# A change to a kernel

A Trainium2 kernel in raw Bass. Each change is traced through the code before it is run; then its result is given, and at the end why.

## The inputs

From the reference program:

~~~python
D_MODEL = 1024
BATCH = 1
SEQ = 256
DEPTH = 1
HEAD_DIM = 64
DIL_PAIRS = ((128, 1), (512, 4), (2048, 16))
DIL_HEADS_PER_GROUP = 4
DIL_HEADS = DIL_HEADS_PER_GROUP * len(DIL_PAIRS)
DIL_WIDTH = DIL_HEADS * HEAD_DIM
DIL_OUT_WIDTH = DIL_HEADS_PER_GROUP * HEAD_DIM
SWA_WINDOW = 128
SWA_Q_HEADS = 8
SWA_KV_HEADS = 2
SWA_Q_WIDTH = SWA_Q_HEADS * HEAD_DIM
SWA_KV_WIDTH = SWA_KV_HEADS * HEAD_DIM
ROPE_THETA = 500000.0
ROPE_DIM = HEAD_DIM // 4
D_FF = 4 * D_MODEL
BLOCK = 128
EPS = 1e-6
NEG = -1e30
IN_SIZES = (DIL_WIDTH, DIL_WIDTH, DIL_WIDTH, SWA_Q_WIDTH, SWA_KV_WIDTH, SWA_KV_WIDTH, D_MODEL, D_MODEL)
IN_WIDTH = sum(IN_SIZES)
DEPTH_2 = 2
MIX_WIDTH = D_MODEL
DIFF_WIDTH = MIX_WIDTH // 2
DIFF_HEADS = DIFF_WIDTH // (2 * HEAD_DIM)
SWA_WIDTH = MIX_WIDTH - DIFF_WIDTH
SWA_Q_HEADS_2 = SWA_WIDTH // HEAD_DIM
SWA_GROUP = SWA_Q_HEADS_2 // SWA_KV_HEADS
WINDOW = 128
D_FF_2 = ((8 * D_MODEL // 3 + 127) // 128) * 128
ROPE_THETA_2 = 10000.0
LN_EPS = 1e-5
def setup_inputs(seed=0):
    out = dict(first_inputs(seed))
    for name, value in second_inputs(seed + 1).items():
        if name != "x":
            out[name + "_2"] = value
    return out
def setup_inputs(seed=0):
    import zlib
    import numpy as np
    out = dict(_drawn_inputs(seed))
    spreads = {}
    factors = {'ln1_g': 8.0,
     'q_norm_a': 8.0,
     'k_norm_a': 8.0,
     'q_norm_b': 8.0,
     'k_norm_b': 8.0,
     'sinks': 64.0,
     'ln2_g': 9.488,
     'diff_lambda_2': 2.891,
     'diff_subln_g_2': 8.0,
     'swa_sink_2': 64.0}
    for name, (base, spread) in spreads.items():
        noise = np.random.default_rng([zlib.crc32(name.encode()), seed]).standard_normal(out[name].shape)
        drawn = base * np.exp(spread * noise) if base else spread * noise
        out[name] = __import__('jax').numpy.asarray(drawn.astype(out[name].dtype))
    for name, factor in factors.items():
        out[name] = (out[name] * factor).astype(out[name].dtype)
    return out
~~~

## The kernel

This version passes the check below. Parts that the changes do not touch are left out, as marked.

~~~python
import math
from contextlib import ExitStack
import numpy as np
import concourse.bass as bass
from concourse import mybir
P = 128
TOK = 256
TT = TOK // P
DM = 1024
KD = DM // P
HD = 64
N1 = 5120
# ... lines 13 to 15 left out
OA_W = DIL_SLOTS * HD
# ... lines 17 to 21 left out
KV = 2
# ... lines 23 to 35 left out
BW = 512
# ... lines 37 to 105 left out
def build(nc, x, positions, ln1_g, w_in, q_norm_a, k_norm_a, q_norm_b, k_norm_b, sinks, w_branch_a,
# ... lines 107 to 120 left out
    x_r = x[0].rearrange("(t p) n -> p t n", p=P)
    out_r = out[0].rearrange("(t p) n -> p t n", p=P)
    ctx = ExitStack()
    with ctx:
# ... lines 125 to 128 left out
        def sem(name):
            return ctx.enter_context(nc.semaphore(name))
        KB = 1024
# ... lines 132 to 144 left out
        xres = sb("xres", [P, TT, DM], at=at_xres)
# ... lines 146 to 156 left out
        ptb1 = [sb(f"ptb1_{j}", [P, 3 * TOK], at=at_att + (50 + 3 * j) * KB) for j in range(2)]
        square1 = sb("square1", [P, 2 * DIL_W], at=at_att + 56 * KB)
        oat_hi = sb("oat_hi", [P, TT, TOK], F32R, at=at_att + 56 * KB)
        oat_lo = sb("oat_lo", [P, TT, TOK], F32R, at=at_att + 58 * KB)
        normed = sb("normed", [P, TT, DM], at=at_att)
        squares = sb("squares", [P, TT, DM], at=at_att)
        cent = sb("cent", [P, TT, DM], at=at_att + 16 * KB)
        hid_a = sb("hid_a", [P, TT, BW], at=at_att + 8 * KB)
        hid_b = sb("hid_b", [P, TT, BW], at=at_att + 12 * KB)
        hidden4 = hid_b[:, :, :].rearrange("p j (k n) -> p (j k) n", n=TOK)
        hidden2 = hidden4[:, 2:4, :]
        proj2 = sb("proj2", [P, TT, N2], at=at_att)
        qkt2 = sb("qkt2", [P, QK2_TILES, TOK], at=at_att + 18 * KB)
        ebuf2 = [sb(f"ebuf2_{j}", [P, 2, TOK + 8], at=at_att + 31 * KB + 2112 * j) for j in range(3)]
        ptb2 = [sb(f"ptb2_{j}", [P, 2 * TOK], at=at_att + (38 + 2 * j) * KB) for j in range(2)]
        maps = sb("maps", [P, HALF, TOK], at=at_ln)
        cos2 = sb("cos2", [P, 2, TT, HD], at=at_att + 42 * KB)
        sin2 = sb("sin2", [P, 2, TT, HD], at=at_att + 43 * KB)
        ot_hi = sb("ot_hi", [P, KD, TOK], F32R, at=at_ht)
        ot_lo = sb("ot_lo", [P, KD, TOK], F32R, at=at_spare)
        g_rows = sb("g_rows", [KD, P], at=at_att + 12 * KB)
        where = [little_at]
        def little(name, shape, dt=F32):
            at = where[0]
            where[0] += -(-math.prod(shape[1:]) * (2 if dt == BF16 else 4) // 32) * 32
            assert where[0] <= at_xres
            return sb(name, shape, dt, at)
        mask = little("mask", [P, 6, TOK], BF16)
        ident = little("ident", [P, P])
        dist = little("dist", [P, P], I32)
        dist4 = little("dist4", [P, 2, P], I32)
        gain = little("gain", [P, 4, HD])
        pos_i = little("pos_i", [P, 2, TT], I32)
        pos_f = little("pos_f", [P, 2, TT])
        inv = little("inv", [P, ROPES])
        ang = little("ang", [P, TT, ROPES])
        turns = little("turns", [P, TT, ROPES])
        part = little("part", [P, TT, ROPES])
        cosb = little("cosb", [P, TT, ROPES])
        sinb = little("sinb", [P, TT, ROPES])
        half = little("half", [P, 24])
        ssum = little("ssum", [P, 24])
        rstd = little("rstd", [P, 24])
        sums = little("sums", [P, TT, 2])
        nmean = little("nmean", [P, TT])
        mv = little("mv", [P, TT, 2])
        lrs = little("lrs", [P, TT])
        hrs = little("hrs", [P, TT])
        g_cols = little("g_cols", [P, KD])
        top = little("top", [P, 4, 2])
        ntop = little("ntop", [P, 4, 2])
        nsink = little("nsink", [P, 4, 2])
        scratch = little("scratch", [P, 1])
        esink = little("esink", [P, 4, 2])
        den = little("den", [P, 4, 2])
        rden = little("rden", [P, 4, 2])
        sink1 = little("sink1", [P, 8])
        sink2 = little("sink2", [P, LAYERS, 8])
        neg_sink2 = little("neg_sink2", [P, LAYERS, 8])
        dlam = little("dlam", [P, LAYERS, 4, HD])
        dprod = little("dprod", [P, LAYERS, 2, HD])
        dsum = little("dsum", [P, LAYERS, 2])
        dexp = little("dexp", [P, LAYERS, 2])
        lam = little("lam", [P, LAYERS])
        one_lam = little("one_lam", [P, LAYERS, 2])
        subg = little("subg", [P, LAYERS, 2 * HD])
        dss = little("dss", [P, TT * 4])
        drs = little("drs", [P, TT * 4])
        mixed = proj1[:, :, DM:2 * DM]
        mix_b = proj1[:, :, 2 * DM:3 * DM]
        ps = ctx.enter_context(nc.psum_tensor("ps", [P, 8, BW], F32))
        loaded = [sem(f"loaded{j}") for j in range(len(raw))]
        half_loaded = [sem(f"half_loaded{j}") for j in range(2)]
        half_hi = sem("half_hi")
        half_lo = sem("half_lo")
        g_rows_loaded = sem("g_rows_loaded")
        g_turned = sem("g_turned")
        g_ready = sem("g_ready")
        half_rstd = sem("half_rstd")
        hi_done = sem("hi_done")
# ... lines 237 to 242 stand in the diff
        mask_pool = sem("mask_pool")
        mask_mod = sem("mask_mod")
        consts_set = sem("consts_set")
        ang_ready = sem("ang_ready")
        trig_ready = sem("trig_ready")
        lam_sum = sem("lam_sum")
        lam_exp = sem("lam_exp")
        rms_sum = sem("rms_sum")
        rms_rstd = sem("rms_rstd")
        xt_src = sem("xt_src")
        xt_tr = sem("xt_tr")
        xt_hi_done = sem("xt_hi_done")
        xt_lo_done = sem("xt_lo_done")
        proj_out = sem("proj_out")
        gate_tile = sem("gate_tile")
        gate_half = sem("gate_half")
        head_sq = sem("head_sq")
        head_ss = sem("head_ss")
        head_rstd = sem("head_rstd")
        roped = sem("roped")
        qk_tr = sem("qk_tr")
        qk_out = sem("qk_out")
        s_ready = sem("s_ready")
        top_ready = sem("top_ready")
        e_ready = sem("e_ready")
        esink_ready = sem("esink_ready")
        pt_ready = sem("pt_ready")
        pt_out = sem("pt_out")
        o_ready = sem("o_ready")
        o_out = sem("o_out")
        rope_read = sem("rope_read")
        v_read = sem("v_read")
        dv_tile = sem("dv_tile")
        rope_tile = sem("rope_tile")
        a_ready = sem("a_ready")
        o_act = sem("o_act")
        drs_ready = sem("drs_ready")
        hid_act = sem("hid_act")
        hid_ready = sem("hid_ready")
        hid_tr = sem("hid_tr")
        branch_tile0 = sem("branch_tile0")
        ht_hi_done = sem("ht_hi_done")
        ht_lo_done = sem("ht_lo_done")
        res_ready = sem("res_ready")
        mean_ready = sem("mean_ready")
        var_ready = sem("var_ready")
        lrs_ready = sem("lrs_ready")
        stored = sem("stored")
        up_tile = sem("up_tile")
        up_read = sem("up_read")
        y_done = sem("y_done")
        def load(sp, u, dst, src):
            if EARLIER[u] is not None:
                sp.wait_ge(used, EARLIER[u] + 1)
            sp.dma_start(dst, src).then_inc(loaded[SLOT_OF[u]], 32)
        def rows_of(u, k=4):
            return raw[SLOT_OF[u]][:, :].rearrange("p (k n) -> p k n", k=k)
        def load_first(eng, u):
            eng.dma_start(rows_of(u)[:, 0:2, :], w_in_r[:, 4 * u:4 * u + 2, 0:BW]).then_inc(half_loaded[u], 16)
            eng.dma_start(rows_of(u)[:, 2:4, :], w_in_r[:, 4 * u + 2:4 * u + 4, 0:BW]).then_inc(loaded[SLOT_OF[u]], 32)
        def load_strip(sp, u, w, col):
            for j in range(2):
                load(sp, u + j, rows_of(u + j), w[:, 4 * j:4 * j + 4, col:col + BW])
        def load_rows(sp, u, src):
            load(sp, u, rows_of(u, 2), src)
        def load_columns(sp, u, w, col):
            load(sp, u, rows_of(u, KD), w[:, :, col:col + BW // 2])
        def load_ffn_in(sp, u, w, s):
            if s > 0:
                for c in range(2):
                    load_columns(sp, u + c, w, c * FF2 + s * FFN_H)
                return
            for j in range(2):
                if EARLIER[u + j] is not None:
                    sp.wait_ge(used, EARLIER[u + j] + 1)
                for c in range(2):
                    sp.dma_start(rows_of(u + j)[:, :, c * FFN_H:(c + 1) * FFN_H],
                                 w[:, 4 * j:4 * j + 4, c * FF2 + s * FFN_H:c * FF2 + (s + 1) * FFN_H]
                                 ).then_inc(loaded[SLOT_OF[u + j]], 16)
        def load_window_rows(sp, u, l, col):
            if EARLIER[u] is not None:
                sp.wait_ge(used, EARLIER[u] + 1)
            for r in range(KV):
                row = BW + r * 4 * HD
                sp.dma_start(rows_of(u)[r * HD:(r + 1) * HD, :, :],
                             w_out_2[l, row:row + 4 * HD, col:col + BW].rearrange("(g d) n -> d g n", d=HD)
                             ).then_inc(loaded[SLOT_OF[u]], 16)
        def load_ln(sp, n, l, j):
            if j == 1:
                sp.wait_ge(o_ready, UNITS * (l + 2))
            sp.wait_ge(xt_src, 4 * n + 4)
            sp.dma_start(ln_g[:, :], ln_g_2[l, j, :].partition_broadcast(P)).then_inc(g_loaded, 16)
            sp.dma_start(ln_b[:, :], ln_b_2[l, j, :].partition_broadcast(P)).then_inc(g_loaded, 16)
        def load_ffn(sp, u, f, l, n):
            wi, wo = ffn_in_r[f][l], ffn_out_r[f][l]
            for s in range(FFN_S):
                if f == s == 1:
                    load_ln(sp, n - 2, l, 1)
                load_ffn_in(sp, u + ffn_up(s), wi, s)
                if s > 0:
                    load_rows(sp, u + ffn_down(s - 1), wo[s - 1])
                if s == 2:
                    load_ln(sp, n, l, 2 * f)
            load_rows(sp, u + ffn_down(FFN_S - 1), wo[FFN_S - 1])
# ... lines 347 to 355 stand in the diff
            load_rows(sp, U_BRANCH, wa_r[:, 0:2, :])
            for j in range(2):
                load_rows(sp, U_BRANCH + 1 + j, wb_r[:, 2 * j:2 * j + 2, :])
            for s in range(2):
                load_strip(sp, U_WOUT1 + 2 * s, w_out_r, s * BW)
            sp.dma_start(ln_g[:, :], ln2_g[0, :].partition_broadcast(P)).then_inc(g_loaded, 16)
            for s in range(MLP_S):
                if s == 1:
                    sp.wait_ge(xt_src, 12)
                if s == 0:
                    load_strip(sp, mlp_up(s), w_up_r, s * BW)
                else:
                    for j in range(2):
                        load_columns(sp, mlp_up(s) + j, w_up_r, s * BW + j * BW // 2)
                if s > 0:
                    for j in range(2):
                        load_rows(sp, mlp_down(s - 1) + j, w_down_r[s - 1, :, 2 * j:2 * j + 2, :])
            for j in range(2):
                load_rows(sp, mlp_down(MLP_S - 1) + j, w_down_r[MLP_S - 1, :, 2 * j:2 * j + 2, :])
            for l in range(LAYERS):
                u, n = U_LAYER + L_UNITS * l, XT1 * (l + 1)
                load_ffn(sp, u, 0, l, n)
                load_strip(sp, u + L_PROJ + P_SQ, w_in2_r[l], SQ2)
                load(sp, u + L_PROJ + P_SKV, rows_of(u + L_PROJ + P_SKV, KD), w_in2_r[l][:, :, SK2:SK2 + 2 * KV * HD])
                load_strip(sp, u + L_PROJ + P_DQ, w_in2_r[l], 0)
                load_strip(sp, u + L_PROJ + P_DK, w_in2_r[l], DK2)
                load_strip(sp, u + L_PROJ + P_DV, w_in2_r[l], DV2)
                for h in range(2):
                    load_window_rows(sp, u + L_WOUT + h, l, h * BW)
                for h in range(2):
                    load(sp, u + L_WOUT + 2 + h, rows_of(u + L_WOUT + 2 + h), w_out2_r[l][:, 0:4, h * BW:(h + 1) * BW])
                load_ffn(sp, u + L_FFN2, 1, l, n + 3)
            for t in range(TT):
                for h in range(2):
                    cols = slice(h * BW, (h + 1) * BW)
                    sp.wait_ge(xt_src, 4 * (XT1 + XT1 * LAYERS) + 2 * t + h + 1)
                    sp.dma_start(out_r[:, t, cols], xres[:, t, cols]).then_inc(stored, 16)
            sp.wait_ge(stored, 32 * TT)
        def scaled_hi(act, u, blocks):
            j = SLOT_OF[u]
            for b in blocks:
                cols, k = slice(b * BW, (b + 1) * BW), 4 * (u % 2) + b
                m = act.activation(whi[j][:, cols], raw[j][:, cols], ACT.Copy, scale=g_cols[:, k:k + 1])
            return m
        def scaled_lo(dve, u, blocks):
            j = SLOT_OF[u]
            for b in blocks:
                cols, k = slice(b * BW, (b + 1) * BW), 4 * (u % 2) + b
                m = dve.scalar_tensor_tensor(wlo[j][:, cols], raw[j][:, cols], g_cols[:, k:k + 1],
                                             whi[j][:, cols].bitcast(F32), ALU.mult, ALU.subtract)
            return m
        def half_split_hi(act, u, h):
            act.wait_ge(half_loaded[u] if h == 0 else loaded[SLOT_OF[u]], 16 if h == 0 else 32)
            scaled_hi(act, u, (2 * h, 2 * h + 1)).then_inc(half_hi if h == 0 else hi_done, 1)
        def half_split_lo(dve, u, h):
            dve.wait_ge(half_hi if h == 0 else hi_done, u + 1)
            scaled_lo(dve, u, (2 * h, 2 * h + 1)).then_inc(half_lo if h == 0 else lo_done, 1)
        def split_hi(act, u):
            j = SLOT_OF[u]
            act.wait_ge(loaded[j], 32 * TURN[u])
            if u < U_BRANCH:
                scaled_hi(act, u, range(4)).then_inc(hi_done, 1)
                return
            act.activation(whi[j][:, :], raw[j][:, :], ACT.Copy).then_inc(hi_done, 1)
        def split_lo(dve, u):
            j = SLOT_OF[u]
            dve.wait_ge(hi_done, u + 1)
            if u < U_BRANCH:
                scaled_lo(dve, u, range(4)).then_inc(lo_done, 1)
                return
            dve.tensor_tensor(wlo[j][:, :], raw[j][:, :], whi[j][:, :].bitcast(F32), ALU.subtract).then_inc(lo_done, 1)
        def split_lo_half(dve, u, h):
            j, part = SLOT_OF[u], slice(h * UB // 2, (h + 1) * UB // 2)
            dve.wait_ge(hi_done, u + 1)
            if u < U_BRANCH:
                m = scaled_lo(dve, u, (2 * h, 2 * h + 1))
            else:
                m = dve.tensor_tensor(wlo[j][:, part], raw[j][:, part], whi[j][:, part].bitcast(F32), ALU.subtract)
            if h == 1:
                m.then_inc(lo_done, 1)
# ... lines 436 to 637 left out
            return HALF + i - FIRST_OUT if i >= FIRST_OUT else None
        def layer_out_act(act, l, f):
            act.wait_ge(o_ready, UNITS * (l + 1) + f + 1)
            if f < HALF:
                g, t = window_unit(f)
                m = act.activation(ot_hi[:, 4 + g, t * P:(t + 1) * P], ps[:, 7, 0:P], ACT.Copy)
            else:
                m = act.activation(rope[:, f % 4, 0:2 * HD], ps[:, out_bank(f), 0:P], ACT.Square, accum_out=dss[:, f - HALF:f - HALF + 1])
            m.then_inc(o_act, 1)
        def layer_read_qk(act, l, e, bank, tile, m):
            act.wait_ge(qk_tr, QK1_BANKS + QK2_BANKS * l + e + 1)
            act.activation(qkt2[:, tile:tile + m, :], ps[:, bank, 0:m * TOK].rearrange("p (k n) -> p k n", k=m),
                           ACT.Copy).then_inc(qk_out, 1)
        def read_window_v(act, l, t):
            act.wait_ge(rope_read, 8 * l + 3 + t)
            act.activation(proj2[:, t, SV2:SV2 + KV * HD], ps[:, 6 + t, KV * HD:2 * KV * HD], ACT.Copy).then_inc(v_read, 1)
        def read_diff_v(act, l, u, t):
            if t == 0:
                act.wait_ge(dv_tile, l + 1)
            else:
                act.wait_ge(used, u + L_PROJ + P_ALL)
            act.activation(proj2[:, t, DV2:DV2 + BW], ps[:, t, :], ACT.Copy).then_inc(v_read, 1)
        def heads_act(act, n, t):
            act.wait_ge(xt_tr, 4 * n + 2 * t + 2)
            act.activation(ot_hi[:, 0:4, t * P:(t + 1) * P], ps[:, 2 + t, :].rearrange("p (k n) -> p k n", k=4),
                           ACT.Copy).then_inc(xt_hi_done, 2)
        def head_square(act, i):
            heads, col = NORMS[i]
            if i > 0:
                act.wait_ge(head_ss, i)
            act.drain()
            act.activation(square1[:, 0:heads * HD], proj1[:, i % 2, col:col + heads * HD], ACT.Square).then_inc(head_sq, 1)
        def rms_act(act, i, toks=range(TT)):
            for t in toks:
                if i > 0:
                    act.wait_ge(res_ready, t + 1)
                act.activation(normed[:, t, :], xres[:, t, :], ACT.Square,
                               accum_out=mv[:, t, 1:2]).then_inc(rms_sum, 1)
        def norm_act(act, q, t):
            act.wait_ge(mean_ready, 2 * q + t + 1)
            act.activation(squares[:, t, :], xres[:, t, :], ACT.Square, bias=nmean[:, t:t + 1],
                           accum_out=mv[:, t, 1:2]).then_inc(var_ready, 1)
        def hidden_act(act, g, u, ffn):
            w = FFN_H if ffn else BW
            for t in range(TT):
                act.wait_ge(used, u + 1)
                act.activation(hid_a[:, t, 0:w], ps[:, t, 0:w], ACT.Silu if ffn else ACT.Relu).then_inc(hid_act, 1)
        def ht_act(act, g, ffn):
            k = (FFN_H if ffn else BW) // P
            for t in range(TT):
                act.wait_ge(hid_tr, hid_turns(g) + t + 1)
                act.activation(ht_hi[0][:, 0:k, t * P:(t + 1) * P],
                               ps[:, HID_BANKS[t], 0:k * P].rearrange("p (k n) -> p k n", k=k),
                               ACT.Copy).then_inc(ht_hi_done, 1)
        def gate_act(act, g):
            act.wait_ge(up_read, 2 * up_index(g) + 1)
            act.activation(hid_b[:, 0, :], hid_a[:, 0, :], ACT.Silu).then_inc(hid_act, 2)
        def ffn_act(act, u, g, f, after):
            for j in range(2):
                split_hi(act, u + ffn_up(1) + j)
            act.activation(scratch[:, :], ident[:, 0:1], ACT.Silu)
            hidden_act(act, g, u + ffn_up(0) + 1, True)
            split_hi(act, u + ffn_down(0))
            ht_act(act, g, True)
            for s in range(1, FFN_S - 1):
                split_hi(act, u + ffn_up(s + 1))
                gate_act(act, g + s)
                split_hi(act, u + ffn_up(s + 1) + 1)
                split_hi(act, u + ffn_down(s))
                act.wait_ge(hid_ready, 2 * (g + s) + 2)
                act.activation(ht_hi[s % 2][:, 0:2, :], hidden2, ACT.Copy).then_inc(ht_hi_done, 2)
            e = FFN_S - 1
            split_hi(act, u + ffn_down(e))
            gate_act(act, g + e)
            for v in after[:1]:
                split_hi(act, v)
            for k in range(2):
                act.wait_ge(hid_ready, 2 * (g + e) + k + 1)
                act.activation(ht_hi[e % 2][:, k, :], hidden2[:, k, :], ACT.Copy).then_inc(ht_hi_done, 1)
            for v in after[1:]:
# ... lines 718 to 724 stand in the diff
            xt_act(act, 0, toks=(0,), halves=(1,))
            half_split_hi(act, 0, 1)
            for h in range(2):
                half_split_hi(act, 1, h)
            rms_act(act, 0, (0,))
            xt_act(act, 0, toks=(1,))
            for s in range(S1_SOLID):
                if s != 1:
                    if s > 0:
                        read_proj1(act, s - 1)
                    split_hi(act, 2 * s + 2)
                else:
                    split_hi(act, 2 * s + 2)
                    read_proj1(act, s - 1)
                split_hi(act, 2 * s + 3)
                if s == 0:
                    rms_act(act, 0, (1,))
                if s == 2:
                    act.wait_ge(ang_ready, 1)
                    act.activation(sinb[:, :, :], ang[:, :, :], ACT.Sin)
                    act.activation(cosb[:, :, :], part[:, :, :], ACT.Sin).then_inc(trig_ready, 1)
                    act.wait_ge(lam_sum, 1)
                    act.activation(dexp[:, :, :], dsum[:, :, :], ACT.Exp).then_inc(lam_exp, 1)
                if s in (3, 4):
                    head_square(act, s - 3)
                if s == 6:
                    head_square(act, 2)
            read_gate(act, S1_GATES)
            read_qk(act, range(6))
            reads = gate_reads()
            for i in range(UNITS + 3):
                for strip_tile in reads.get(i, ()):
                    read_gate_tile(act, *strip_tile)
                if i == SQUARES_3:
                    head_square(act, 3)
                if i < UNITS:
                    exps(act, i)
                if 0 <= i - 2 < UNITS:
                    read_pt(act, i - 2)
                if TURN_QB <= i < TURN_QB + 3:
                    read_qk(act, (6 + i - TURN_QB,))
                if i == TURN_OA:
                    branch_a_act(act)
                if i == TURN_OB0:
                    branch_b_act(act, 0)
                if i in STEP_HI:
                    split_hi(act, STEP_HI[i])
            branch_b_act(act, 1)
            split_hi(act, U_WOUT1 + 1)
            xt_act(act, 2, toks=(0,))
            split_hi(act, U_WOUT1 + 2)
            xt_act(act, 2, toks=(1,))
            split_hi(act, U_WOUT1 + 3)
            split_hi(act, mlp_up(0))
            rms_act(act, 1, (0,))
            split_hi(act, mlp_up(0) + 1)
            xt_act(act, 3, toks=(0,))
            rms_act(act, 1, (1,))
            xt_act(act, 3, toks=(1,))
            for j in range(2):
                split_hi(act, mlp_up(1) + j)
            hidden_act(act, 0, mlp_up(0) + 1, False)
            split_hi(act, mlp_down(0))
            ht_act(act, 0, False)
            split_hi(act, mlp_down(0) + 1)
            for s in range(1, MLP_S):
                for j in range(2):
                    if s < MLP_S - 1:
                        split_hi(act, mlp_up(s + 1) + j)
                    act.wait_ge(hid_ready, 2 * s + j + 1)
                    act.activation(ht_hi[s % 2][:, 2 * j:2 * j + 2, :], hidden4[:, 2 * j:2 * j + 2, :],
                                   ACT.Copy).then_inc(ht_hi_done, 1)
                for j in range(2):
                    split_hi(act, mlp_down(s) + j)
            for j in range(2):
                split_hi(act, U_LAYER + j)
            xt_act(act, XT1)
            for l in range(LAYERS):
                u, g, n = U_LAYER + L_UNITS * l, MLP_S + 2 * FFN_S * l, XT1 * (l + 1)
                ffn_act(act, u, g, 2 * l, (u + L_PROJ, u + L_PROJ + 1))
                norm_act(act, 3 * l, 0)
                xt_act(act, n + 1, toks=(0,))
                norm_act(act, 3 * l, 1)
                split_hi(act, u + L_PROJ + 2)
                xt_act(act, n + 1, toks=(1,))
                for v in (3, 4, 5):
                    split_hi(act, u + L_PROJ + v)
# ... lines 812 to 852 left out
        def branch_b_dve(dve, t):
            tok = slice(t * P, (t + 1) * P)
# ... lines 855 to 857 left out
        def xt_dve(dve, n, tiles=KD, toks=range(TT), banks=XT_BANKS, halves=range(2)):
            for t in toks:
                for b in halves:
                    m = min(4, tiles - 4 * b)
                    ks, tok = slice(4 * b, 4 * b + m), slice(t * P, (t + 1) * P)
# ... lines 863 to 896 left out
        def read_out(dve, u):
            dve.wait_ge(o_ready, u + 1)
            o, (h, qt) = ps[:, 6, :], unit1(u)
            if u < HALF:
                cols = [h * HD]
            else:
                cols = [OA_W + (4 * r + h) * HD for r in range(KV)]
            for r, c in enumerate(cols):
# ... lines 905 to 929 left out
        def rope_tables2(dve):
            for j, scale in enumerate((SCALE, 1.0)):
                for h in range(2):
                    cols = slice(h * ROPE2, (h + 1) * ROPE2)
                    dve.tensor_scalar(cos2[:, j, :, cols], cosb[:, :, ROPE1:ROPES], scale, None, ALU.mult)
                    dve.tensor_scalar(sin2[:, j, :, cols], sinb[:, :, ROPE1:ROPES], scale if h == 0 else -scale, None, ALU.mult)
# ... lines 936 to 967 left out
        def layer_out_dve(dve, l, f):
            dve.wait_ge(o_act, UNITS * l + f + 1)
            g, t = window_unit(f)
            tok = slice(t * P, (t + 1) * P)
# ... lines 972 to 980 left out
        def heads_dve(dve, n, t):
            tok = slice(t * P, (t + 1) * P)
# ... lines 983 to 1009 left out
        def rms_dve(dve, i, toks=range(TT)):
            dve.wait_ge(g_loaded, 16)
            for t in toks:
                dve.wait_ge(rms_rstd, 2 * i + t + 1)
                for h in range(2):
                    cols = slice(h * BW, (h + 1) * BW)
                    dve.scalar_tensor_tensor(normed[:, t, cols], xres[:, t, cols], lrs[:, t:t + 1], ln_g[:, cols],
# ... lines 1017 to 1023 left out
        def ht_dve(dve, g, ffn):
            k = (FFN_H if ffn else BW) // P
            for t in range(TT):
                tok = slice(t * P, (t + 1) * P)
# ... lines 1028 to 1038 left out
        def ffn_dve(dve, u, g, after):
# ... lines 1040 to 1060 left out
            for k in range(2):
                cols = slice(k * TOK, (k + 1) * TOK)
# ... lines 1063 to 1071 left out
                dve.tensor_tensor(hid_b[:, 1, cols], hid_a[:, 1, cols], hid_b[:, 0, cols], ALU.mult).then_inc(hid_ready, 1)
# ... lines 1073 to 1080 left out
        def norm_dve(dve, q, n, y, u, ffn, last=False):
            def add(t, h):
                xs, src = xres[:, t, h * BW:(h + 1) * BW], ps[:, 4 + 2 * t + h if ffn else 4 * h + t, :]
# ... lines 1084 to 1096 left out
            def centre(t):
                dve.scalar_tensor_tensor(cent[:, t, :], xres[:, t, :], nmean[:, t:t + 1], ln_g[:, :], ALU.add, ALU.mult)
            def scale(t):
                dve.drain()
                dve.wait_ge(lrs_ready, 2 * q + t + 1)
                for h in range(2):
                    cols = slice(h * BW, (h + 1) * BW)
                    dve.scalar_tensor_tensor(xres[:, t, cols], cent[:, t, cols], lrs[:, t:t + 1], ln_b[:, cols],
# ... lines 1105 to 1163 left out
        def _(dve):
# ... lines 1165 to 1233 left out
            def add_branches(t, h, done):
                cols = slice(h * BW, (h + 1) * BW)
                if done is not None:
                    dve.wait_ge(*done)
                return dve.tensor_tensor(xres[:, t, cols], xres[:, t, cols], ps[:, 2 * h + t, :], ALU.add)
# ... lines 1239 to 1256 left out
                for j in range(2):
                    if s < MLP_S - 1:
                        split_lo(dve, mlp_up(s + 1) + j)
                    dve.wait_ge(used, mlp_up(s) + j + 1)
                    up_sum(dve, j, 0, 2).then_inc(up_read, 1)
                    dve.drain()
                    dve.scalar_tensor_tensor(hid_b[:, j, :], hid_a[:, j, :], 0.0, hid_a[:, j, :],
                                             ALU.max, ALU.mult).then_inc(hid_ready, 1)
                    ht_rest(dve, s, s % 2, 2 * j, 2, hidden4[:, 2 * j:2 * j + 2, :], j + 1, 1)
                for j in range(2):
                    split_lo(dve, mlp_down(s) + j)
            for j in range(2):
                split_lo(dve, U_LAYER + j)
            for t in range(TT):
                for h in range(2):
                    cols = slice(h * BW, (h + 1) * BW)
                    if t == h == 1:
                        dve.wait_ge(used, U_LAYER)
                    else:
                        dve.wait_ge(y_done, 1 + 2 * t + h + 1)
                    dve.tensor_tensor(xres[:, t, cols], xres[:, t, cols], ps[:, 4 + 2 * t + h, :],
                                      ALU.add).then_inc(xt_src, 1)
            xt_dve(dve, XT1)
            for l in range(LAYERS):
                u, g, n, q = U_LAYER + L_UNITS * l, MLP_S + 2 * FFN_S * l, XT1 * (l + 1), 3 * l
                y, last = 4 + 8 * l, l == LAYERS - 1
                ffn_dve(dve, u, g, (u + L_PROJ, u + L_PROJ + 1))
                norm_dve(dve, q, n + 1, y, u + L_PROJ - 1, True)
                split_lo(dve, u + L_PROJ + 2)
                rotate_out(dve, l, P_SQ, 0, 0, (rope_tile, 4 * l + 1))
                split_lo(dve, u + L_PROJ + 3)
                rotate_out(dve, l, P_SQ, 1, 1, (used, u + L_PROJ + P_SKV))
                split_lo(dve, u + L_PROJ + 4)
                rotate_out(dve, l, P_SKV, 0, 6, (rope_tile, 4 * l + 2))
                rotate_out(dve, l, P_SKV, 1, 7, (used, u + L_PROJ + P_DQ))
                split_lo(dve, u + L_PROJ + 5)
                for i in range(STEPS + 2):
                    if i == HEADS_0 + 1:
                        heads_dve(dve, n + 2, 0)
                    if i < UNITS:
                        layer_max(dve, l, i)
                    if 0 <= i - 1 < UNITS:
                        layer_probs(dve, l, i - 1)
                    if 3 <= i < HALF + 3:
                        layer_out_dve(dve, l, i - 3)
                    if FIRST_OUT < i <= STEPS:
                        sub_norm(dve, l, out_of_step(i - 1))
                    if i in ATT_ROPES:
                        part, t = ATT_ROPES[i]
                        rotate_out(dve, l, part, t, t, (rope_tile, 4 * l + (3 if part == P_DQ else 4)) if t == 0 else
                                   (used, u + L_PROJ + part + 2))
                    if i in ATT_LO:
                        split_lo_half(dve, u + L_PROJ + ATT_LO[i][0], ATT_LO[i][1])
                split_lo_half(dve, u + L_FFN2 + 1, 1)
                heads_dve(dve, n + 2, 1)
                norm_dve(dve, q + 1, n + 3, y + 3, u + L_FFN2 - 1, False)
                ffn_dve(dve, u + L_FFN2, g + FFN_S, () if last else (u + L_UNITS, u + L_UNITS + 1))
                norm_dve(dve, q + 2, n + 4, y + 5, u + L_UNITS - 1, True, last)
        def block_of(w, u, b, width=BW):
            return w[SLOT_OF[u]][:, b * width:(b + 1) * width]
        def tile_mm(pe, hi, lo, k, u, b, t, bank, start, stop, width=BW):
            o, tok = ps[:, bank, 0:width], slice(t * P, (t + 1) * P)
            pe.matmul(o, hi[:, k, tok], block_of(whi, u, b, width), start=start, stop=False)
            pe.matmul(o, hi[:, k, tok], block_of(wlo, u, b, width), start=False, stop=False)
            return pe.matmul(o, lo[:, k, tok], block_of(whi, u, b, width), start=False, stop=stop)
        def strip_block(pe, u, k, banks, width=BW):
            n = 4 * BW // width
            v, b = u + k // n, k % n
            if b == 0:
                pe.wait_ge(lo_done, v + 1)
            for t in range(TT):
                m = tile_mm(pe, xt_hi, xt_lo, k, v, b, t, banks[t], k == 0, k == KD - 1, width)
            if b == n - 1:
                m.then_inc(used, 1)
        def strip(pe, u, banks, width=BW, between=None, at=2):
            for k in range(KD):
                strip_block(pe, u, k, banks, width)
                if between is not None and k == at:
                    between()
        def pair(par):
# ... lines 1337 to 1343 stand in the diff
                m = pe.transpose(ps[:, banks[2 * t + b], i * P:(i + 1) * P], src[:, t, k * P:(k + 1) * P], ident[:, :])
            m.then_inc(xt_tr, 1)
        def first_tile(pe, n, u, t, bank, before_last=None):
            o, tok = ps[:, bank, :], slice(t * P, (t + 1) * P)
            for k in range(KD):
                if k % 4 == 0:
                    pe.wait_ge(xt_hi_done, 4 * n + 2 * t + k // 4 + 1)
                    if t == 0:
                        pe.wait_ge(lo_done, u + k // 4 + 1)
                pe.matmul(o, xt_hi[:, k, tok], block_of(whi, u + k // 4, k % 4), start=k == 0, stop=False)
                pe.matmul(o, xt_hi[:, k, tok], block_of(wlo, u + k // 4, k % 4), start=False, stop=False)
            for k in range(KD):
                if k % 4 == 0:
                    pe.wait_ge(xt_lo_done, 4 * n + 2 * t + k // 4 + 1)
                if k == 4 and before_last is not None:
                    before_last()
                m = pe.matmul(o, xt_lo[:, k, tok], block_of(whi, u + k // 4, k % 4), start=False, stop=k == KD - 1)
                if t == TT - 1 and k % 4 == 3:
                    m.then_inc(used, 1)
            return m
        def pairs_of_first_tile(pe, q, what):
            o, tok, u = ps[:, 0, :], slice(0, P), q // 2
            if what == "hi hi":
                pe.wait_ge(hi_done if q % 2 else half_hi, u + 1)
                pe.wait_ge(xt_hi_done, u + 1)
            elif what == "lo hi":
                pe.wait_ge(xt_lo_done, u + 1)
            else:
                pe.wait_ge(lo_done if q % 2 else half_lo, u + 1)
            for k in range(2 * q, 2 * q + 2):
                x = xt_lo if what == "lo hi" else xt_hi
                w = wlo if what == "hi lo" else whi
                pe.matmul(o, x[:, k, tok], block_of(w, u, k % 4), start=what == "hi hi" and k == 0,
                          stop=what == "hi lo" and k == KD - 1)
        def first_projection(pe):
            pairs_of_first_tile(pe, 0, "hi hi")
            pairs_of_first_tile(pe, 0, "lo hi")
            pairs_of_first_tile(pe, 1, "hi hi")
            pairs_of_first_tile(pe, 1, "lo hi")
            pairs_of_first_tile(pe, 0, "hi lo")
            pairs_of_first_tile(pe, 2, "hi hi")
            pairs_of_first_tile(pe, 2, "lo hi")
            pairs_of_first_tile(pe, 1, "hi lo")
            pairs_of_first_tile(pe, 3, "hi hi")
            pairs_of_first_tile(pe, 3, "lo hi")
            pairs_of_first_tile(pe, 2, "hi lo")
            for b in range(2):
                xt_half_pe(pe, 0, 1, b, xres)
            pairs_of_first_tile(pe, 3, "hi lo")
            first_tile(pe, 0, 0, 1, 1)
        def first_strip(pe, n, src, u, turned=1, banks=XT_BANKS, tile=None):
            for b in range(turned, 2):
                xt_half_pe(pe, n, 0, b, src, KD, banks)
            m = first_tile(pe, n, u, 0, 0, lambda: xt_half_pe(pe, n, 1, 0, src, KD, banks))
            if tile is not None:
                m.then_inc(tile, 1)
            xt_half_pe(pe, n, 1, 1, src, KD, banks)
            first_tile(pe, n, u, 1, 1)
        def tiles_strip(pe, u, bank0, late):
            for t in range(TT):
                for k in range(KD):
                    if t == 0 and k % 4 == 0:
                        pe.wait_ge(lo_done, u + k // 4 + 1)
                    if t == 1 and k == KD - 1:
                        late()
                    m = tile_mm(pe, xt_hi, xt_lo, k, u + k // 4, k % 4, t, bank0 + t, k == 0, k == KD - 1)
                    if t == 1 and k % 4 == 3:
                        m.then_inc(used, 1)
                if t == 0:
                    m.then_inc(y_done, 1)
        def qk_pe(pe, e):
            if e == 6:
                pe.wait_ge(roped, 4)
            before = e - 4 if e < 6 else e - 1
            if before >= 0:
                pe.wait_ge(qk_out, before + 1)
            for i in range(min(2, QK1_TILES - 2 * e)):
                for t in range(TT):
                    m = pe.transpose(ps[:, qk_bank(e), (2 * i + t) * P:(2 * i + t + 1) * P],
                                     qk_src1(2 * e + i, t), ident[:, :])
# ... lines 1424 to 1427 left out
        def scores(pe, u):
# ... lines 1429 to 1438 left out
            for i, (r, qtile, ktile) in enumerate(parts):
                rows = slice(r * HD, (r + 1) * HD)
# ... lines 1441 to 1514 left out
        def layer_scores(pe, l, f):
# ... lines 1516 to 1532 left out
            for r in range(KV):
                rows = slice(r * HD, (r + 1) * HD)
# ... lines 1535 to 1614 left out
        def up_unit(pe, u, j, k):
            o, w = ps[:, UP_BANKS[j] + k, :], SLOT_OF[u]
            tile = lambda b: slice(b * BW // 2 + k * P, b * BW // 2 + (k + 1) * P)
# ... lines 1618 to 1647 left out
        def ffn_pe(pe, u, g, f, n, late=None, banks=XT_BANKS):
            e = FFN_S - 1
            first_strip(pe, n, xres, u, banks=banks)
# ... lines 1651 to 1679 left out
        def _(pe):
# ... lines 1681 to 1683 left out
            pe.wait_ge(g_rows_loaded, 16)
            pe.transpose(ps[:, 0, 0:KD], g_rows[:, :], ident[0:KD, 0:KD]).then_inc(g_turned, 1)
            for b in range(2):
                xt_half_pe(pe, 0, 0, b, xres)
# ... lines 1688 to 1751 left out
            for t in range(TT):
                pe.wait_ge(ht_lo_done, 2 * e + 2)
                for h in range(2):
                    for k in range(4):
                        if t == h == 1 and k == 3:
                            xt_half_pe(pe, XT1, 0, 0, xres)
# ... lines 1758 to 1762 left out
            for l in range(LAYERS):
                u, g, n = U_LAYER + L_UNITS * l, MLP_S + 2 * FFN_S * l, XT1 * (l + 1)
                ffn_pe(pe, u, g, 2 * l, n, lambda: xt_half_pe(pe, n + 1, 0, 0, xres))
                first_strip(pe, n + 1, xres, u + L_PROJ, tile=rope_tile)
# ... lines 1767 to 1797 left out
                for t in range(TT):
                    pe.wait_ge(xt_lo_done, 4 * (n + 2) + 2 * t + 2)
                    for h in range(2):
                        for k in range(4):
                            if t == h == 1 and k == 3:
                                xt_half_pe(pe, n + 3, 0, 0, xres, KD, XT_BANKS_MIX)
# ... lines 1804 to 1808 left out
                ffn_pe(pe, u + L_FFN2, g + FFN_S, 2 * l + 1, n + 3,
                       None if l == LAYERS - 1 else lambda: xt_half_pe(pe, n + 4, 0, 0, xres), XT_BANKS_MIX)
_INS = ['x', 'positions', 'ln1_g', 'w_in', 'q_norm_a', 'k_norm_a', 'q_norm_b', 'k_norm_b', 'sinks', 'w_branch_a',
# ... lines 1812 to 1827 left out
~~~

## The check

Each version is built for the chip and then run in the instruction-level simulator with its race detector on. The run must end, and the outputs must be finite and agree with the reference within bounds. A version can fail by a data race, a semaphore race, a deadlock, NaN or inf, wrong values, a read of memory that it has not written, or a refusal by the build. The simulator fills memory that was never written with NaN and refuses most reads of bytes that still belong to an earlier tile.

## Change 1, to the kernel above

~~~diff
--- before.py
+++ after.py
@@ -237,6 +237,7 @@
         lo_done = sem("lo_done")
         used = sem("used")
         x_loaded = [sem(f"x_loaded{t}") for t in range(TT)]
+        x_half_loaded = sem("x_half_loaded")
         const_loaded = sem("const_loaded")
         g_loaded = sem("g_loaded")
         ident_ready = sem("ident_ready")
@@ -347,9 +348,8 @@
         block = ctx.enter_context(nc.Block())
         @block.sync
         def _(sp):
-            sp.dma_start(xres[:, 0, :], x_r[:, 0, :]).then_inc(x_loaded[0], 16)
-            sp.dma_start(g_rows[:, :], ln1_g[0, :].rearrange("(k p) -> k p", p=P)).then_inc(g_rows_loaded, 16)
-            load_first(sp, 1)
+            for u in range(2):
+                load_first(sp, u)
             sp.dma_start(xres[:, 1, :], x_r[:, 1, :]).then_inc(x_loaded[1], 16)
             for s in range(1, S1):
                 load_strip(sp, 2 * s, w_in_r, s * BW)
@@ -718,7 +718,11 @@
                 split_hi(act, v)
         @block.scalar
         def _(act):
-            load_first(act, 0)
+            for h in range(2):
+                cols = slice(h * BW, (h + 1) * BW)
+                act.dma_start(xres[:, 0, cols], x_r[:, 0, cols]).then_inc(x_half_loaded if h == 0 else x_loaded[0], 16)
+                if h == 0:
+                    act.dma_start(g_rows[:, :], ln1_g[0, :].rearrange("(k p) -> k p", p=P)).then_inc(g_rows_loaded, 16)
             act.wait_ge(g_ready, 1)
             half_split_hi(act, 0, 0)
             act.wait_ge(xt_hi_done, 1)
@@ -1337,7 +1341,7 @@
             return (2 * par, 2 * par + 1)
         def xt_half_pe(pe, n, t, b, src, tiles=KD, banks=XT_BANKS):
             if n == 0:
-                pe.wait_ge(x_loaded[t], 16)
+                pe.wait_ge(x_half_loaded if t == b == 0 else x_loaded[t], 16)
             else:
                 pe.wait_ge(xt_src, 4 * n + 2 * t + b + 1)
             for i, k in enumerate(range(4 * b, min(4 * b + 4, tiles))):
~~~

### Trace

1. The diff, hunk by hunk.
   - Hunk 1 adds one semaphore, `x_half_loaded`.
   - Hunk 2, sync queue: removes the whole-tile load of `xres[:, 0, :]` (to `x_loaded[0]`) and the `g_rows` load. `load_first(sp, 1)` becomes `load_first(sp, u)` for u = 0, 1. It touches `raw[SLOT_OF[0]]`, `raw[SLOT_OF[1]]`, `half_loaded[0..1]` and `loaded[...]`.
   - Hunk 3, scalar queue: removes `load_first(act, 0)` and adds two loads of `xres[:, 0, cols]`, 512 columns each, with the `g_rows` load between them. It touches `x_half_loaded`, `x_loaded[0]` and `g_rows_loaded`.
   - Hunk 4, tensor queue: the n == 0 wait in `xt_half_pe` takes `x_half_loaded` for t = b = 0 and `x_loaded[t]` otherwise.

2. Hunk 1. Could the new name exceed the semaphore supply? The Trainium skill's overview gives 256 hardware semaphores per NeuronCore, of which some are reserved. The printed list holds about eighty named ones, plus one per raw slot, so one more is small. The name is created in `build` before any block body uses it. The semaphore starts with no increments and receives exactly one.

3. Hunk 2, the weights. For u = 0, `load_first` writes `rows_of(0)[:, 0:2, :]` from `w_in_r[:, 0:2, 0:BW]` and adds 16 to `half_loaded[0]`, then writes `[:, 2:4, :]` from `w_in_r[:, 2:4, 0:BW]` and adds 32 to `loaded[SLOT_OF[0]]`. For u = 1 the sources are `4:6` and `6:8`. Each is issued exactly once, since the scalar queue's call is gone. The lines moved between queues, and sources, destinations and amounts are the same.

4. Does a reader of the weights rely on the issuing queue? `half_split_hi(act, 0, 0)` waits `half_loaded[0]` at 16 and reads blocks 0 and 1, the bytes of `[:, 0:2, :]`. With h = 1 it waits `loaded[SLOT_OF[0]]` at 32 and reads blocks 2 and 3. The second DMA may finish before the first, as completion is not FIFO per issuer, but each half has its own semaphore. For u = 1, `half_split_hi(act, 1, 0)` waits `half_loaded[1]`, and h = 1 waits `loaded[SLOT_OF[1]]`. No wait uses one half's count as proof of the other.

5. Is `loaded[SLOT_OF[0]]` ambiguous for a later turn? The next unit in that slot goes through `load`, which first waits `used` at `EARLIER[u] + 1`. For EARLIER = 0 that is `used` ≥ 1. The first `used` increment comes from `first_tile` at t = 1, k = 3, after PE has used the unit's split blocks. Those splits required both loads of unit 0, so the 32 of the first turn has arrived before another increment can be issued. The value seen by a wait of 32 has one source.

6. Hunk 3, coverage of the token tile. h = 0 writes columns 0:512 and h = 1 writes 512:1024 of `xres[:, 0, :]`, from the same columns of `x_r[:, 0, :]`. Together they are the former 1024 columns, disjoint. Each operand is 128 partitions with a contiguous 2 KiB row, float32 to float32. The skill's DMA page allows a plain copy on the ACT queue. The `g_rows` transfer, `[8, 128]`, is also plain and without a cast.

7. Hunk 3, semaphore values. `x_half_loaded` gets 16 from one DMA. `x_loaded[0]` gets 16 from one DMA, now the h = 1 half only. `g_rows_loaded` gets 16 from one DMA. The DMA page warns that two DMAs in flight on one semaphore can satisfy a wait early; here no semaphore is shared, so 16 means full landing in each case.

8. Hunk 4, transposes. The first PE calls are `for b in range(2): xt_half_pe(pe, 0, 0, b, xres)`. With b = 0, t = 0 the wait is `x_half_loaded` ≥ 16. The loop covers k = 0..3 and reads `src[:, 0, k * P:(k + 1) * P]`, columns 0:512, exactly the h = 0 transfer. With b = 1 the wait is `x_loaded[0]` ≥ 16 and k = 4..7 reads columns 512:1024, exactly h = 1. If the halves land in reverse order, both waits still hold for their own bytes.

9. The other n = 0 calls are in `first_projection`: `xt_half_pe(pe, 0, 1, b, xres)`, b = 0, 1. `t == b == 0` is false for t = 1 with either b, so the wait is `x_loaded[1]` ≥ 16. The sync queue still issues the full `xres[:, 1, :]` load to it. For n > 0 the branch with `xt_src` is untouched.

10. Who else reads `xres[:, 0, :]` early under the old meaning of `x_loaded[0]`? `rms_act(act, 0, (0,))` has no wait for i = 0 and squares all 1024 columns. Before it the queue runs `act.wait_ge(xt_hi_done, 1)` and `xt_act(act, 0, toks=(0,), halves=(1,))`. The second handles the transposed second half, whose producer is PE's b = 1 step and its `m.then_inc(xt_tr, 1)`. PE reached that only after its own wait on `x_half_loaded` for b = 0, then on `x_loaded[0]`. The skill states matmuls complete in program order, so `xt_tr` at 2 covers both landings. The body of `xt_act` is left out; its function is copying those PSUM columns, and PE's two waits precede the increment that publishes them. The suspicion closes on the step 8 waits plus that handoff.

11. Does a vector or pool instruction wait on `x_loaded[0]` and read the whole tile? The printed vector uses of `xres` (`rms_dve`, `add_branches`, `norm_dve` and the adds just before `xt_dve(dve, XT1)`) come later, and `rms_dve` waits `rms_rstd`, which follows the scalar sums. The start of the vector block is left out, so no unseen wait is assumed.

12. The `g_rows` move. PE waits `g_rows_loaded` ≥ 16 before `pe.transpose(ps[:, 0, 0:KD], g_rows[:, :], ...)`. That wait, not a queue, protects the read. `g_rows` lies at `at_att + 12 * KB` for 512 bytes; `normed` spans 8 KiB from `at_att`, so the first squares do not touch it. `hid_b`, which does overlap, is written only after the PE chain that consumed `g_rows`.

13. Could the new order hang? Scalar issues its three DMAs before `act.wait_ge(g_ready, 1)`, and sync issues its four weight DMAs and the t = 1 load before any slot wait. So `g_rows`, both halves of token tile 0 and units 0 and 1 are all on their way with nothing waited for. PE's waits on `g_rows_loaded`, `x_half_loaded` and `x_loaded[0]` are all met, and no cycle forms.

14. Weighing. Every transfer is still issued once, each half of the token tile has its own semaphore and matching reader, and the weight halves keep theirs. The riskiest new access is the unguarded scalar read of columns 0:512 in `rms_act(act, 0, (0,))`, now loaded apart from the rest; PE's wait `x_half_loaded if t == b == 0 else x_loaded[t]`, run for b = 0 before the b = 1 handoff, covers it. A remaining doubt is a left-out reader of `x_loaded[0]`. The forecast is that the version passes.

Verdict before the run: it passes the check (chance of passing: 94 in 100).

### Result

The version passed the check. It also gave the right result on a Trainium2 chip.

## Why change 1 passed

A near version failed with a semaphore race:

~~~text
SemaphoreRace: PE (I-4347) waits for semaphore $118 x_loaded0 >= 16, which can be met by Activation (I-870) (incremented it to 16) and also by Activation (I-872) (incremented it to 32): on hardware the wait may pass after either.
~~~

From that version to this one:

~~~diff
--- before.py
+++ after.py
@@ -238,4 +238,5 @@
         used = sem("used")
         x_loaded = [sem(f"x_loaded{t}") for t in range(TT)]
+        x_half_loaded = sem("x_half_loaded")
         const_loaded = sem("const_loaded")
         g_loaded = sem("g_loaded")
@@ -720,5 +721,5 @@
             for h in range(2):
                 cols = slice(h * BW, (h + 1) * BW)
-                act.dma_start(xres[:, 0, cols], x_r[:, 0, cols]).then_inc(x_loaded[0], 16)
+                act.dma_start(xres[:, 0, cols], x_r[:, 0, cols]).then_inc(x_half_loaded if h == 0 else x_loaded[0], 16)
                 if h == 0:
                     act.dma_start(g_rows[:, :], ln1_g[0, :].rearrange("(k p) -> k p", p=P)).then_inc(g_rows_loaded, 16)
@@ -730,5 +731,4 @@
             for h in range(2):
                 half_split_hi(act, 1, h)
-            act.wait_ge(x_loaded[0], 32)
             rms_act(act, 0, (0,))
             xt_act(act, 0, toks=(1,))
@@ -1342,5 +1342,5 @@
         def xt_half_pe(pe, n, t, b, src, tiles=KD, banks=XT_BANKS):
             if n == 0:
-                pe.wait_ge(x_loaded[t], 16 * (b + 1) if t == 0 else 16)
+                pe.wait_ge(x_half_loaded if t == b == 0 else x_loaded[t], 16)
             else:
                 pe.wait_ge(xt_src, 4 * n + 2 * t + b + 1)
~~~

The first token tile now arrives as two DMAs issued from the scalar queue, and PE starts transposing after only one has landed. That was the place to break. The line that keeps it right is `pe.wait_ge(x_half_loaded if t == b == 0 else x_loaded[t], 16)`: each semaphore gets one increment of 16, from the half whose columns are then read.

The near version sent both halves to `x_loaded[0]` and had PE wait for 16 and then 32. The message names PE (I-4347) waiting for `x_loaded0 >= 16`, met by Activation I-870 (to 16) and also by I-872 (to 32). The two ids are likely the h = 0 and h = 1 loads. The rule comes from the message, and the DMA page agrees: two DMAs in flight on one semaphore can fill a count together, so 16 need not mean that the first half has landed.

The near version's `act.wait_ge(x_loaded[0], 32)` before `rms_act(act, 0, (0,))` is gone as well. What stands in for it is the chain of PE's two waits, in order, then `m.then_inc(xt_tr, 1)`, which the scalar queue likely awaits in `xt_act` (body left out). This version ran correctly on a Trainium2 chip.

The trace in hindsight. The forecast was right. Steps 7 and 8 decided it: one DMA per semaphore, and each PE wait matched to the columns it reads. Step 2's count is false. Step 10 rested on the left-out body of `xt_act` for the handoff to `rms_act`; step 11 left open the start of the vector block. The pass settles in the simulator that no unordered read of `xres[:, 0, :]` remains, and the chip run gave the right result. Step 2's count of about eighty names is too high: the printed list creates 67 semaphores besides those of the raw slots (63 single names and two each for `half_loaded` and `x_loaded`). The conclusion stands, and the build accepted the new semaphore.

To carry over. When one DMA is split so that a consumer can start on the first part, check that any increment of a part's semaphore that its wait does not count is ordered after that wait or after the increments it counts, and that any reader of the whole still follows every part's wait.
